# A change to a kernel

A Trainium2 kernel in raw Bass. Each change is traced through the code before it is run; then its result is given, and at the end why.

## The inputs

From the reference program:

~~~python
D_MODEL = 1024
BATCH = 1
SEQ = 256
DEPTH = 1
HEAD_DIM = 64
N_SWA_HEADS = 8
N_SWA_KV = 2
WINDOW = 128
BLOCK = 128
N_DSA_HEADS = 4
N_IDX_HEADS = 4
IDX_DIM = 64
TOPK_MAX = 256
N_MEM_HEADS = 4
MEM_LEN = 256
N_BRANCH = 3
D_FF = 4 * D_MODEL
ROPE_THETA = 10000.0
EPS = 1e-6
SWA_WIDTH = N_SWA_HEADS * HEAD_DIM
SWA_KV_WIDTH = N_SWA_KV * HEAD_DIM
DSA_WIDTH = N_DSA_HEADS * HEAD_DIM
MEM_WIDTH = N_MEM_HEADS * HEAD_DIM
IN_SPLITS = (SWA_WIDTH, SWA_KV_WIDTH, SWA_KV_WIDTH,
             DSA_WIDTH, HEAD_DIM, HEAD_DIM,
             N_IDX_HEADS * IDX_DIM, IDX_DIM, N_IDX_HEADS,
             MEM_WIDTH, N_BRANCH * D_MODEL)
D_IN = sum(IN_SPLITS)
DEPTH_2 = 2
N_A_LAYERS = DEPTH_2 // 2
N_B_LAYERS = DEPTH_2 - N_A_LAYERS
DN_ALPHA = (2.0 * DEPTH_2) ** 0.25
DN_BETA = (8.0 * DEPTH_2) ** -0.25
LN_EPS = 1e-5
FFN_DIM = int(math.ceil(8 * D_MODEL / 3 / 256)) * 256
SGU_HIDDEN = 4 * D_MODEL
SGU_HALF = SGU_HIDDEN // 2
SGU_GROUPS = 8
SGU_CHUNK = 128
N_HEADS = 16
def setup_inputs(seed=0):
    out = dict(first_inputs(seed))
    for name, value in second_inputs(seed + 1).items():
        if name != "x":
            out[name + "_2"] = value
    return out
def setup_inputs(seed=0):
    import zlib
    import numpy as np
    out = dict(_drawn_inputs(seed))
    spreads = {}
    factors = {'g_mix': 3.291,
     'b_gate': 8.0,
     'sinks': 23.624,
     'g_mem': 8.0,
     'g_mlp': 3.131,
     'g_final': 2.758,
     'rel_table_2': 4.062,
     'sgu_ln_g_2': 8.0,
     'sgu_ln_b_2': 51.02,
     'sgu_b_s_2': 4.737,
     'cmp_b1_2': 22.891}
    for name, (base, spread) in spreads.items():
        noise = np.random.default_rng([zlib.crc32(name.encode()), seed]).standard_normal(out[name].shape)
        drawn = base * np.exp(spread * noise) if base else spread * noise
        out[name] = jnp.asarray(drawn.astype(out[name].dtype))
    for name, factor in factors.items():
        out[name] = (out[name] * factor).astype(out[name].dtype)
    return out
~~~

## The kernel

This version passes the check below. Parts that the changes do not touch are left out, as marked.

~~~python
from contextlib import ExitStack
import numpy as np
import concourse.bass as bass
from concourse import mybir
F32 = mybir.dt.float32
I32 = mybir.dt.int32
BF16 = mybir.dt.bfloat16
F32R = mybir.dt.float32r
ACT = mybir.ActivationFunctionType
ALU = mybir.AluOpType
AX = mybir.AxisListType
P = 128
S = 256
NB = S // P
D = 1024
KT = D // P
HD = 64
UNIT = 2048
UC = UNIT // KT
# ... lines 20 to 27 stand in the diff
GONE = -3e38
RMS_EPS, LN_EPS = 1e-6, 1e-5
ALPHA = (2.0 * 2) ** 0.25
C_QS, C_KS, C_VS, C_QD, C_KD, C_VD, C_QI, C_KI, C_WI, C_QM, C_GATE = (
    0, 512, 640, 768, 1024, 1088, 1152, 1408, 1472, 1476, 1732)
N_PROJ = -(-C_GATE // UC)
N_IDX = 4
TOPK = min(256, S // 4)
T_QS, T_KS, T_QD, T_KD, T_QI, T_KI, T_QM, N_TURN = 0, 4, 5, 7, 8, 10, 11, 13
R_COLS = T_QM * P
MLP_CHUNKS = 4 * D // UC
FFN = 2816
FFN_CHUNKS = FFN // UC
# ... lines 41 to 46 left out
NH, NG = 16, 4
N_CMP = S // 16 - 1
CMP_KEYS = [sum(16 * n + 31 <= (b + 1) * P - 1 for n in range(N_CMP)) for b in range(NB)]
# ... lines 50 to 56 stand in the diff
TOK = {0: 3, 1: 5, 3: 8}
def plan_units():
    u = [("proj", i) for i in range(N_PROJ)] + [("memkv", i) for i in range(2)]
# ... lines 60 to 91 left out
def plan_tiles():
    names = []
    def norm(n):
        return [("n", n, b, h) for b in range(NB) for h in range(2)]
    def half_norm(n, b):
        return [("n", n, b, h) for h in range(2)]
# ... lines 98 to 100 left out
    def mix(steps):
        out = []
        for s in steps:
            if s[0] == "G":
                out += [("g", 2 * s[1] + s[2])]
# ... lines 106 to 113 stand in the diff
    names += mix(MIX1)
    names += [("mw", j) for j in range(KT // 2)] + [("mg", ft) for ft in range(KT)]
    names += norm(2)
# ... lines 117 to 137 left out
    held, out, turn = [0] * 8, {}, 0
    for seq, name in enumerate(names):
# ... lines 140 to 155 left out
        else:
            bank, turn = turn % 4, turn + 1
# ... lines 158 to 160 left out
UNITS = {name: i for i, name in enumerate(plan_units())}
SPLITS = dict(UNITS)
SPLIT_NAMES = list(SPLITS)
ORDER = plan_units()
GATES = 12
# ... lines 166 to 172 stand in the diff
        if name not in SPLITS:
            continue
# ... lines 175 to 196 left out
def split_free(name):
    q = SPLITS[name]
    held = [n for n in ORDER if n in SPLITS and SPLITS[n] < q and split_slot(SPLITS[n]) == split_slot(q)]
    return UNITS[held[-1]] + 1 if held else 0
def width(name):
# ... lines 202 to 208 stand in the diff
            9: ("w2", 3, FFN_CHUNKS - 1)}
ACC_NORM = {name: n for n, name in ACC_DONE.items()}
# ... lines 211 to 229 left out
def two_blocks(nc, t, out):
    ctx = ExitStack()
    with ctx:
        def sb(name, shape, dt=F32):
            return ctx.enter_context(nc.sbuf_tensor(name, shape, dt))
        def place(offset):
# ... lines 236 to 239 left out
        def sem(name):
            return ctx.enter_context(nc.semaphore(name))
        banks = [ctx.enter_context(nc.psum_tensor(f"bank{i}", [P, 512], F32)) for i in range(8)]
        acc = banks[4:8]
# ... lines 244 to 246 left out
        ring = sb("ring", [P, SLOTS, UNIT])
        resid = sb("resid", [P, NB, D])
        xn = sb("xn", [P, NB, D])
        hT_hi = sb("hT_hi", [P, KT, S], F32R)
        hT_lo = sb("hT_lo", [P, KT, S], F32R)
        act_out = sb("act_out", [P, 4, 512])
        gain_rows = sb("gain_rows", [P, 2, D])
        gain_bc, bias_bc = gain_rows[:, 0, :], gain_rows[:, 1, :]
        place(128)
        with nc.sbuf_tensor("shared_rows", [P, 3 * MLP_BODY * 512], F32) as shared_rows:
# ... lines 257 to 262 left out
        with nc.sbuf_tensor("arena", [P, ARENA], F32) as arena:
            pass
        two = sb("two", [P, 2, KT, S], F32R)
# ... lines 266 to 269 left out
        const = sb("const", [P, N_CONST])
        zeros = sb("zeros", [P, S])
        ones = sb("ones", [1, P])
        colv = sb("colv", [P, N_COLV])
# ... lines 274 to 276 left out
        stats = sb("stats", [P, NB, 4, 6])
        mv = sb("mv", [P, NB, 2])
        msq = sb("msq", [P, NB])
        sd = sb("sd", [P, NB])
        rstd = sb("rstd", [P, NB])
# ... lines 282 to 292 left out
        pos_i = sb("pos_i", [P, NB], I32)
        pos_f = sb("pos_f", [P, NB])
# ... lines 295 to 301 stand in the diff
            at[0] += n
            if len(shape) == 1:
                return a
            names = "abcd"[:len(shape)]
            return a.rearrange("p (%s) -> p %s" % (" ".join(names), " ".join(names)),
                               **{x: s for x, s in zip(names[:-1], shape[:-1])})
# ... lines 308 to 311 left out
        at = [0]
        memt = take(at, NB, D, of=shared_rows)
# ... lines 314 to 319 stand in the diff
        pc = take(at, NB, NH, 32, of=shared_rows)
        pcT = take(at, NG, S, of=shared_rows)
        at = [2 * KT * S]
# ... lines 323 to 326 left out
        at = [2 * KT * S]
        proj = take(at, NB, C_GATE)
# ... lines 329 to 338 left out
        both_hT = (hT_hi, hT_lo)
        both_two = (two[:, 0], two[:, 1])
        at = [0]
# ... lines 342 to 348 left out
        at = [0]
# ... lines 350 to 366 left out
        rel_dram = nc.dram_tensor("rel_scratch", (NH, P, N_REL), F32, kind="Internal")
# ... lines 368 to 371 left out
        row_valid = const[:, K_ROW:K_ROW + 1]
        arrived = [sem(f"arrived{i}") for i in range(SLOTS)]
        half_done = sem("half_done")
# ... lines 375 to 381 stand in the diff
        mem_in, ident_in, const_in, vec_in, rel_in, sink_ld, pos_in = (
            sem(n) for n in ("mem_in", "ident_in", "const_in", "vec_in", "rel_in", "sink_ld", "pos_in"))
        fills = sem("fills")
        gb_in = sem("gb_in")
        sgu_in = sem("sgu_in")
# ... lines 387 to 390 left out
        cols_ready = sem("cols_ready")
        var_ready, sd_ready, xn_ready = sem("var_ready"), sem("sd_ready"), sem("xn_ready")
        ht_rounded = sem("ht_rounded")
        angle_ready, trig_ready = sem("angle_ready"), sem("trig_ready")
# ... lines 395 to 416 left out
        def tile_ready(eng, name):
            eng.wait_ge(tile_done, TILES[name][2] + 1)
            return bank_of(name)
        def tile_copied(eng, name):
            eng.wait_ge(tile_read[TILES[name][0]], TILES[name][1] + 1)
        def frees(name):
            return tile_read[TILES[name][0]]
        def two_streams(cols):
            return cols.rearrange("p (t c) -> p c t", t=2)
# ... lines 426 to 435 left out
        def halves(q, n):
            place = split_slot(q)
            if place == EXTRA:
                return [r.rearrange("p k s -> p (k s)")[:, 0:n] for r in both_two]
            at = split_shift(q)
            return [split[:, place, part, at:at + n] for part in range(2)]
        def parts(name, k):
            return [r.rearrange("p (k c) -> p k c", k=k) for r in halves(SPLITS[name], width(name))]
        def chained(eng, step):
            count = [0]
            def link(ins):
                ins.then_inc(step, 1)
                count[0] += 1
                eng.wait_ge(step, count[0])
# ... lines 450 to 493 left out
        def pair_bank(i, p):
            return acc[(4 * i + p) % 3]
# ... lines 496 to 503 stand in the diff
                return w.rearrange("(r k p) c -> r p k c", p=P, k=2)[r]
            w_in = t["w_in"][0]
# ... lines 506 to 510 left out
            def source(name):
# ... lines 512 to 531 left out
            def load(name):
                u = UNITS[name]
                if u >= SLOTS:
                    sp.wait_ge(split_ready, AHEAD + SPLITS[ORDER[u - SLOTS]] + 1)
                if name[0] == "pdm":
                    for j, w in enumerate((t["w_proj_dsa"][0], t["w_proj_mem"][0])):
                        sp.dma_start(ring[:, u % SLOTS, j * D:(j + 1) * D].rearrange("p (k c) -> p k c", k=2),
                                     w.rearrange("(k p) c -> p k c", p=P)[:, :, name[1] * 512:(name[1] + 1) * 512]
                                     ).then_inc(arrived[u % SLOTS], 16)
                    return
                src = source(name)
                n = src.shape[1] * src.shape[2]
                dst = ring[:, u % SLOTS, 0:n].rearrange("p (k c) -> p k c", k=src.shape[1])
                sp.dma_start(dst, src).then_inc(arrived[u % SLOTS], 16)
# ... lines 546 to 548 left out
            def load_loop(first, turns, sources, between=None):
# ... lines 550 to 555 left out
                with sp.Fori(1, turns) as i:
                    for k, src in enumerate(sources):
                        s = (u + k) % SLOTS
                        view = src(i)
                        dst = ring[:, s, :].rearrange("p (k c) -> p k c", k=view.shape[1])
                        split = sp.snap(i * BODY + (AHEAD + q + k - SLOTS + 1))
                        sp.wait_ge(split_ready, split)
                        sp.dma_start(dst, view).then_inc(arrived[s], 16)
            def column(w, c):
                return lambda i: w[:, :, bass.ds(sp.snap(i * (c[0] * UC) + c[1] * UC), UC)]
            def rows(w, c):
                return lambda i: w[bass.ds(sp.snap(i * c[0] + c[1]), 1)].rearrange("r p k c -> (r p) k c")
            def second_cmp():
                sp.wait_ge(cmp_used, 1)
                load_cmp(1, 0)
                sp.wait_ge(tile_done, TILES[("cr", 0)][2] + 1)
                load_cmp(1, 1)
            def ffn(f):
# ... lines 574 to 576 left out
                for k in range(FFN_BODY):
                    body += [column(w1[f], (FFN_BODY, k + 1)), column(w3[f], (FFN_BODY, k + 1)),
                             rows(w2[f], (FFN_BODY, k))]
                load_loop(("w1", f, 1), (FFN_CHUNKS - 1) // FFN_BODY, body, second_cmp if f == 2 else None)
                load(("w2", f, FFN_CHUNKS - 1))
# ... lines 582 to 592 stand in the diff
            some("memkv", 2)
            some("gate", 12)
# ... lines 595 to 610 left out
            sp.wait_ge(unit_used, UNITS[("w2", 1, FFN_CHUNKS - 1)] + 1)
# ... lines 612 to 620 left out
            for b in range(NB):
                for h in range(2):
                    sp.wait_ge(xn_ready, 4 * 9 + 2 * b + h + 1)
                    sp.dma_start(out[0, b * P:(b + 1) * P, h * 512:(h + 1) * 512],
                                 resid[:, b, h * 512:(h + 1) * 512]).then_inc(stored, 16)
            sp.wait_ge(stored, 16 * 4)
        @block.tensor
        def _(pe):
            owed = [0]
            def mm(o, lhsT, rhs, start, stop):
                ins = pe.matmul(o, lhsT, rhs, start=start, stop=stop)
                return ins
            def settle(ins):
                if owed[0]:
                    ins.then_inc(unit_used, owed[0])
                    owed[0] = 0
            def open_tile(name):
                b, held, _ = TILES[name]
                if held:
                    pe.wait_ge(tile_read[b], held)
                return banks[b]
            def have(name):
                if name in SPLITS:
                    pe.wait_ge(split_ready, AHEAD + SPLITS[name] + 1)
                else:
                    u = UNITS[name]
                    pe.wait_ge(arrived[u % SLOTS], arrival(u))
            def turn(o, a, n=P):
                return pe.transpose(o, a, ident[0:n, 0:n])
            def passes(k, last):
                return ((0, 0, k == 0, False), (0, 1, False, False), (1, 0, False, k == last))
            def up_T_split(o, unit, c0, n, norm=None, act=both_hT):
                for k in range(KT):
                    if norm is not None:
                        normed(norm, NB - 1, k)
                    for w, a, start, stop in passes(k, KT - 1):
                        ins = mm(o, unit[w][:, k, c0:c0 + n], two_streams(act[a][:, k, :]), start, stop)
# ... lines 658 to 669 stand in the diff
                        ins = mm(o, act[a][:, k, b * P:(b + 1) * P], two_streams(unit[w][:, k, 0:n]), start,
                                 stop)
                        if start:
                            settle(ins)
                return ins
# ... lines 675 to 693 left out
            def down_last(before, last, n):
                units = [before]
                def add(u, b, h, ks=range(2)):
                    unit, act = units[u]
# ... lines 698 to 706 left out
                add(1, 0, 0).then_inc(half_done, 1)
                add(1, 0, 1).then_inc(half_done, 1)
                add(0, 1, 0)
                add(1, 1, 0).then_inc(half_done, 1)
                add(0, 1, 1).then_inc(unit_used, 1)
                for h in range(2):
                    if n < 9:
                        turn_rows(n, 0, h)
# ... lines 715 to 721 stand in the diff
                    ins = turn(o[:, k * P:(k + 1) * P], rows[:, b, (h * 4 + k) * P:(h * 4 + k + 1) * P])
                    if k == 0:
                        settle(ins)
                ins.then_inc(tile_done, 1)
# ... lines 726 to 729 left out
            def down_all(kind, n):
                def unit(i):
# ... lines 732 to 735 left out
                for i in range(2):
                    down_split(*unit(i), opens=i == 0)
                down_last(unit(2), lambda: unit(3), n)
# ... lines 739 to 782 stand in the diff
                up_T_split(o[:, 0:S], parts(("memkv", 0), KT), f * P, P, None if f else 1, both_two).then_inc(tile_done, 1)
            owed[0] += 1
            have(("memkv", 1))
            for b in range(NB):
                o = open_tile(("mv", b))
                up_tok_split(o[:, 0:S], parts(("memkv", 1), KT), S, b, None, both_two).then_inc(tile_done, 1)
            owed[0] += 1
            def gate(i, f):
                have(("gate", i))
                o = open_tile(("g", 2 * i + f))
                up_T_split(o[:, 0:S], parts(("gate", i), KT), f * P, P).then_inc(tile_done, 1)
# ... lines 794 to 796 left out
            for i in range(-(-N_TURN // 2)):
                o = open_tile(("turn", i))
                for j in range(2 * i, min(2 * i + 2, N_TURN)):
                    for b in range(NB):
                        src = roped[:, b, j * P:(j + 1) * P] if j < T_QM else \
# ... lines 802 to 807 left out
                tile_copied(pe, ("turn", i))
            tile_copied(pe, ("mk", 1))
            tile_copied(pe, ("mv", 1))
# ... lines 811 to 816 left out
                tiles = [open_pair(("I", 2 * half + a)) for a in range(2)]
# ... lines 818 to 1301 left out
            unit, rows = wo(1)
# ... lines 1303 to 1305 left out
            down_half(unit, rows, 1).then_inc(unit_used, 1)
            pair_values(N_PAIR - 1)
            down_last(wo(2), lambda: wo(3), 8)
            ffn(3)
# ... lines 1310 to 1324 stand in the diff
                free = split_free(name) if i is None else i * BODY + (u - SPLIT + 1)
                act.wait_ge(arrived[u % SLOTS], (0 if i is None else i * (16 * BODY // SLOTS)) + arrival(u))
                if i is not None or free:
                    act.wait_ge(unit_used, free)
                if name == ("wout", 3):
                    act.wait_ge(unit_used, UNITS[("pdm", 1)] + 1)
                elif name == ("so", 7):
                    act.wait_ge(hid_ready, MLP_CHUNKS + FFN_CHUNKS + 8)
                act.activation(halves(q if i is None else q + BODY, n)[0], ring[:, u % SLOTS, 0:n],
                               ACT.Copy).then_inc(hi_ready, 1)
            def round_next(name, k):
                round_unit(ORDER[UNITS[name] + k])
            def deviation(n, b):
                act.wait_ge(var_ready, NB * n + b + 1)
# ... lines 1339 to 1378 stand in the diff
                deviation(n, 0)
                round_turned(n, 0)
                if between:
                    round_unit(between)
                deviation(n, 1)
                if after:
                    after()
                round_turned(n, 1)
            def copy_tile(name, dst, cols=S):
                o = tile_ready(act, name)
                act.activation(dst, o[:, 0:cols], ACT.Copy).then_inc(frees(name), 1)
            def copy_streams(name, dst, cols=S, scale=1.0):
                o = tile_ready(act, name)
                act.activation(in_order(dst), from_streams(o[:, 0:cols]), ACT.Copy, scale=scale).then_inc(frees(name), 1)
# ... lines 1393 to 1417 stand in the diff
            for b in range(NB):
                copy_streams(("mv", b), vm[:, b, :])
            round_unit(("gate", 2))
            def gate(i, f):
                f += 2 * i
                o = tile_ready(act, ("g", f))
# ... lines 1424 to 1429 stand in the diff
                copy_tile(("turn", i), qkT[:, 2 * i:2 * i + n, :].rearrange("p a s -> p (a s)"), n * S)
            gate(0, 1)
# ... lines 1432 to 1441 left out
            def copy_probs(n):
                tiles = attention(n)
                for p in range(4):
# ... lines 1445 to 1448 left out
                    dst = probT[:, (4 * n + p) % 4].rearrange("p a k q -> p a (k q)")[:, :, 0:w]
                    src = o[:, :].rearrange("p (a s) -> p a s", a=2)[:, :, 0:w]
                    act.activation(dst, src, ACT.Copy).then_inc(frees(("T", n, p)), 1)
            def copy_out(n):
                act.wait_ge(pv_done, 4 * n + 4)
                dst, src = out_place(n, 0)
                act.activation(dst, src, ACT.Copy).then_inc(o_rounded, 1)
# ... lines 1456 to 1728 left out
        def _(dve):
            link = chained(dve, dve_step)
            dve.sem_inc(split_ready, AHEAD)
            def angles():
                dve.wait_ge(const_in, 16)
# ... lines 1734 to 1751 left out
                dve.tensor_scalar(ang[:, 3], ang[:, 1], -1.0, float(np.pi / 2), ALU.mult, ALU.add).then_inc(angle_ready, 1)
            def low_unit(name, i=None, offset=0):
                u, q = UNITS[name] + offset, SPLITS[name] + offset
                dve.wait_ge(hi_ready, (0 if i is None else i * BODY) + (q + 1))
                if i is None and ORDER[u - 1] in BY_POOL:
                    dve.wait_ge(split_ready, AHEAD + q)
                n = width(name)
                hi, lo = halves(q if i is None else q + BODY, n)
# ... lines 1760 to 1809 stand in the diff
                else:
                    dve.wait_ge(half_done, 3 * (n - 2) + 2 * b + h + 1)
                r = resid[:, b, h * 512:(h + 1) * 512].rearrange("p (t c) -> p t c", t=2)
# ... lines 1813 to 1816 left out
            def add(n, b, h):
                add_rows(n, b, h)
                add_stats(b, h)
            def finish(n, b):
# ... lines 1821 to 1825 left out
                ins.then_inc(var_ready, 1)
                if b == 0:
                    dve.wait_ge(gb_in, gain_loads(n))
                dst = xn if n == 2 else resid
                for h in range(2):
                    cols = slice(h * 512, (h + 1) * 512)
# ... lines 1832 to 1834 left out
                    else:
                        if h == 0:
                            dve.wait_ge(var_ready, NB * n + b + 1)
                        link(dve.scalar_tensor_tensor(out=d, in0=r, scalar=mv[:, b, 0:1], in1=gain_bc[:, cols],
                                                      op0=ALU.subtract, op1=ALU.mult))
                    if h == 0:
                        dve.wait_ge(sd_ready, NB * n + b + 1)
# ... lines 1842 to 1847 left out
                    ins.then_inc(xn_ready, 1)
            def low_turned(n, b, h):
                name = ("n", n, b, h)
# ... lines 1851 to 1858 stand in the diff
                finish(n, 0)
                add_rows(n, 1, 0)
                if n < 9:
                    low_turned(n, 0, 0)
                add_stats(1, 0)
                if n < 9:
                    low_turned(n, 0, 1)
                add(n, 1, 1)
                finish(n, 1)
# ... lines 1868 to 1891 stand in the diff
                v = proj[:, :, c0:c0 + nh * HD].rearrange("p b (h e) -> p b h e", e=HD)
                x1, x2 = v[:, :, :, 0:32], v[:, :, :, 32:64]
                sin, cos = (trig[:, i].unsqueeze(2).to_broadcast([P, NB, nh, 32]) for i in range(2))
# ... lines 1895 to 2382 left out
        def _(pool):
            link = chained(pool, pool_step)
            def low_unit(name):
                q, u = SPLITS[name], UNITS[name]
                hi, lo = halves(q, UNIT)
                pool.wait_ge(hi_ready, q + 1)
                pool.wait_ge(split_ready, AHEAD + q)
                pool.tensor_tensor(lo, ring[:, u % SLOTS, :], hi.bitcast(F32), ALU.subtract).then_inc(split_ready, 1)
# ... lines 2391 to 2394 left out
            def load_rows(n):
                if n > 2:
                    pool.wait_ge(xn_ready, 4 * n)
                if n < 4:
                    row = t["g_mlp"][0] if n == 2 else t["g_final"]
                    pool.dma_start(gain_bc, row.partition_broadcast(P)).then_inc(gb_in, 16)
                else:
                    l, j = (n - 4) // 3, (n - 4) % 3
                    pool.dma_start(gain_bc, t["ln_g_2"][l, j].partition_broadcast(P)).then_inc(gb_in, 16)
                    pool.dma_start(bias_bc, t["ln_b_2"][l, j].partition_broadcast(P)).then_inc(gb_in, 16)
# ... lines 2405 to 2410 stand in the diff
            for ft in range(KT):
                pool.wait_ge(gated_parts, ft + 1)
                link(pool.tensor_tensor(gate_tile(ft), gate_tile(ft), gate_tile(8 + ft), ALU.add))
                pool.tensor_tensor(gate_tile(ft), gate_tile(ft), gate_tile(16 + ft), ALU.add).then_inc(merged_raw, 1)
# ... lines 2415 to 2422 left out
            rows = rel_dram.ap().rearrange("h (r i) n -> (h r) i n", r=P // NH)
# ... lines 2424 to 2439 left out
            pool.dma_start(sgu_g, t["sgu_ln_g_2"][0].partition_broadcast(P)).then_inc(sgu_in, 16)
            chunk_of_first(6)
            pool.dma_start(sgu_b, t["sgu_ln_b_2"][0].partition_broadcast(P)).then_inc(sgu_in, 16)
# ... lines 2443 to 2474 left out
    consts = np.zeros((P, N_CONST), np.float32)
# ... lines 2476 to 2495 left out
    consts, onehot = shape_constants()
# ... lines 2497 to 2505 left out
~~~

## The check

Each version is built for the chip and then run in the instruction-level simulator with its race detector on. The run must end, and the outputs must be finite and agree with the reference within bounds. A version can fail by a data race, a semaphore race, a deadlock, NaN or inf, wrong values, a read of memory that it has not written, or a refusal by the build. The simulator fills memory that was never written with NaN and refuses most reads of bytes that still belong to an earlier tile.

## Change 1, to the kernel above

~~~diff
--- before.py
+++ after.py
@@ -20,8 +20,9 @@
 SLOTS = 3
 SPLIT = 3
 AHEAD = SLOTS - 1
-WARM_FIRST = 6
-WARM_START = 12
+WARM_START = 9
+WARM_TURN = 3
+WARM_FIRST = 4
 PROBS = 4
 BODY = 6
 NEG = -1e30
@@ -50,7 +51,7 @@
 N_REL = 2 * P + P - 1
 N_FFN = 4
 MLP_BODY, FFN_BODY = 3, 2
-V_GMIX, V_GMEM, V_GMLP, V_GFIN, V_LNG, V_LNB, V_BG, N_VEC = 0, 1, 2, 3, 4, 10, 16, 19
+V_BG, N_VEC = 0, 3
 V_B1, V_PE, N_COLV = KT * N_VEC, KT * N_VEC + 4, KT * N_VEC + 4 + 32
 K_ID, K_SWA, K_CAUSAL, K_FREQ, K_ROW, N_CONST = 0, 128, 384, 640, 672, 673
 KV_ORDER = (3, 5, 0, 1, 2, 4)
@@ -106,8 +107,9 @@
             elif s[0] == "T":
                 out += [("T", s[1], p) for p in range(4)]
         return out
-    names += half_norm(0, 0) + [("vec",)] + half_norm(0, 1)
-    names += [("p", i, b) for i in range(5) for b in range(NB)] + norm(1)
+    names += half_norm(0, 0) + [("p", 0, 0)] + half_norm(0, 1) + [("p", 1, 0), ("p", 0, 1), ("p", 1, 1)]
+    names += [("p", i, b) for i in range(2, 4) for b in range(NB)]
+    names += half_norm(1, 0) + [("p", 4, 0)] + half_norm(1, 1) + [("p", 4, 1), ("vec",)]
     names += [("p", i, b) for i in range(5, N_PROJ) for b in range(NB)]
     names += [("mk", f) for f in range(2)] + [("mv", b) for b in range(NB)]
     names += [("g", 0)] + [("turn", i) for i in range(-(-N_TURN // 2))] + [("g", 1)]
@@ -166,7 +168,7 @@
 EXTRA = SPLIT
 LAST = {("wout", 3), ("md", MLP_CHUNKS - 1), ("so", 7), ("wo", 3)} | {("w2", f, FFN_CHUNKS - 1) for f in range(N_FFN)}
 SECOND = {("w3", 0, 0), ("sv", 1), ("w3", 1, 0), ("kv", 5), ("q", 0), ("w3", 3, 0)}
-BY_POOL = SECOND | {("pdm", 1)}
+BY_POOL = SECOND | {("pdm", 1), ("proj", 0)}
 def plan_split_slots():
     slots, turn = [], 0
     for name in ORDER:
@@ -202,7 +204,7 @@
     return KT * (3 * NH if name == ("qg", 0) else UC)
 def arrival(u):
     held = [ORDER[j][0] for j in range(u % SLOTS, u + 1, SLOTS)]
-    return 16 * (len(held) + held.count("pdm"))
+    return 16 * (len(held) + held.count("pdm") + (u % SLOTS == UNITS[("proj", 0)]))
 TILES = plan_tiles()
 ACC_DONE = {2: ("wout", 3), 3: ("md", MLP_CHUNKS - 1), 4: ("w2", 0, FFN_CHUNKS - 1), 5: ("so", 7),
             6: ("w2", 1, FFN_CHUNKS - 1), 7: ("w2", 2, FFN_CHUNKS - 1), 8: ("wo", 3),
@@ -295,7 +297,6 @@
         trig = sb("trig", [P, 2, NB, 32])
         ang = sb("ang", [P, 4, NB, 32])
         probT = act_out[:].rearrange("p a (x k q) -> p a x k q", x=2, k=2)
-        hT_tmp = act_out[:].rearrange("p a (x s) -> p (a x) s", x=2)
         def take(at, *shape, of=None):
             n = int(np.prod(shape))
             a = (arena if of is None else of)[:, at[0]:at[0] + n]
@@ -314,6 +315,7 @@
         vec_rows = take(at, D, of=shared_rows)[0:N_VEC]
         pe_rows = take(at, P, of=shared_rows)[0:32]
         b1_rows = take(at, P, of=shared_rows)[0:4]
+        g_mix_row = take(at, D, of=shared_rows)[0:1]
         roped = take([0], NB, R_COLS, of=shared_rows)
         rel = [xn_flat.rearrange("p (h s) -> p h s", s=S), take([0], NH // 2, S, of=shared_rows)]
         at = [NH // 2 * S]
@@ -375,7 +377,9 @@
         unit_used = sem("unit_used")
         hi_ready = sem("hi_ready")
         split_ready = sem("split_ready")
-        hT_rounded, hT_ready = sem("hT_rounded"), sem("hT_ready")
+        hT_rounded = sem("hT_rounded")
+        first_hi, first_lo = sem("first_hi"), sem("first_lo")
+        g_mix_in, g_mix_ready, g_mem_in = sem("g_mix_in"), sem("g_mix_ready"), sem("g_mem_in")
         tile_done = sem("tile_done")
         tile_read = [sem(f"tile_read{i}") for i in range(8)]
         x_in = [sem(f"x_in{b}") for b in range(NB)]
@@ -496,8 +500,11 @@
         block = ctx.enter_context(nc.Block())
         @block.sync
         def _(sp):
-            for b in range(NB):
-                sp.dma_start(resid[:, b, :], t["x"][0, b * P:(b + 1) * P, :]).then_inc(x_in[b], 16)
+            def load_x(b, h):
+                sp.dma_start(resid[:, b, h * 512:(h + 1) * 512], t["x"][0, b * P:(b + 1) * P, h * 512:(h + 1) * 512]
+                             ).then_inc(x_in[b], 16)
+            for h in range(2):
+                load_x(0, h)
             def up(w, c0, n=UC):
                 return w.rearrange("(k p) c -> p k c", p=P)[:, :, c0:c0 + n]
             def down(w, r):
@@ -582,11 +589,19 @@
             def some(kind, n):
                 for i in range(n):
                     load((kind, i))
-            load(("proj", 0))
-            sp.wait_ge(vec_in, 16 * 9)
-            sp.dma_start(const[:, P:N_CONST], t["consts"][:, P:N_CONST]).then_inc(const_in, 16)
+            def load_first(h):
+                dst = ring[:, 0, h * 4 * UC:(h + 1) * 4 * UC].rearrange("p (k c) -> p k c", k=4)
+                sp.dma_start(dst, source(("proj", 0))[:, 4 * h:4 * h + 4, :]).then_inc(arrived[0], 16)
+            load_first(0)
+            load_first(1)
+            for h in range(2):
+                load_x(1, h)
             load(("proj", 1))
             load(("proj", 2))
+            sp.dma_start(const[:, P:N_CONST], t["consts"][:, P:N_CONST]).then_inc(const_in, 16)
+            sp.dma_start(vec_rows, t["b_gate"].rearrange("a (r d) -> (a r) d", d=D)).then_inc(vec_in, 16)
+            sp.dma_start(b1_rows, t["cmp_b1_2"].rearrange("s (m p) -> (s m) p", p=P)).then_inc(vec_in, 16)
+            sp.dma_start(pe_rows, t["cmp_pe_2"].rearrange("s (j o) d -> (s j) (o d)", o=2)).then_inc(vec_in, 16)
             sp.dma_start(memt, t["mem"][0].rearrange("(b p) d -> p b d", p=P)).then_inc(mem_in, 16)
             for i in range(3, N_PROJ):
                 load(("proj", i))
@@ -658,12 +673,13 @@
                         if start:
                             settle(ins)
                 return ins
-            def up_tok_split(o, unit, n, b, norm=None, act=both_hT, turns=None, hidden=None):
+            def up_tok_split(o, unit, n, b, norm=None, act=both_hT, turns=None, turned_rows=1,
+                             hidden=None):
                 for k in range(KT):
                     if norm is not None:
                         normed(norm, b, k)
                     if turns is not None and k in (4, 6):
-                        turn_rows(turns, 1, (k - 4) // 2)
+                        turn_rows(turns, turned_rows, (k - 4) // 2)
                     if hidden is not None and k == 6:
                         hidden(0)
                     for w, a, start, stop in passes(k, KT - 1):
@@ -715,7 +731,7 @@
                     ins = add(1, 1, 1, (h,))
                 ins.then_inc(unit_used, 1)
             def turn_rows(n, b, h):
-                rows = xn if n == 2 else resid
+                rows = xn if n <= 2 else resid
                 pe.wait_ge(xn_ready, 4 * n + 2 * b + h + 1)
                 o = open_tile(("n", n, b, h))
                 for k in range(4):
@@ -739,44 +755,61 @@
             def keep_warm(n):
                 nil = zeros[:, :].bitcast(BF16)
                 for _ in range(n):
-                    settle(mm(acc[0][:, :], nil[:, 0:P], nil[:, 0:512], True, True))
-            def norm(n, b):
-                pe.wait_ge(xn_ready, 4 * n + 2 * b + 2)
-                for h in range(2):
-                    o = open_tile(("n", n, b, h))
-                    for k in range(4):
-                        ins = turn(o[:, k * P:(k + 1) * P], xn[:, b, (h * 4 + k) * P:(h * 4 + k + 1) * P])
-                        if k == 0:
-                            settle(ins)
-                    ins.then_inc(tile_done, 1)
+                    settle(mm(acc[2][:, :], nil[:, 0:P], nil[:, 0:512], True, True))
             def normed(n, b, k):
                 if k % 4 == 0:
-                    if n < 2:
-                        pe.wait_ge(hT_ready, 4 * n + 2 * b + k // 4 + 1)
-                    else:
-                        tile_copied(pe, ("n", n, b, k // 4))
+                    tile_copied(pe, ("n", n, b, k // 4))
+            def spread_gain():
+                pe.wait_ge(g_mix_in, 16)
+                for h in range(2):
+                    settle(mm(acc[h][:, :], ones[:, :], g_mix_row[:, h * 512:(h + 1) * 512], True, True
+                              ).then_inc(g_mix_ready, 1))
+            def proj_unit(i, b, norm=None, **extra):
+                have(("proj", i))
+                n = min(UC, C_GATE - i * UC)
+                o = open_tile(("p", i, b))
+                up_tok_split(o[:, 0:n], parts(("proj", i), KT), n, b, norm, **extra).then_inc(tile_done, 1)
+                owed[0] += b
+            def first_unit(b):
+                unit = parts(("proj", 0), KT)
+                o = open_tile(("p", 0, b))
+                rows = slice(b * P, (b + 1) * P)
+                for h in range(2):
+                    ks = range(4 * h, 4 * h + 4)
+                    pe.wait_ge(first_hi, h + 1)
+                    pe.wait_ge(hT_rounded, 2 * b + h + 1)
+                    for k in ks:
+                        mm(o[:, 0:UC], hT_hi[:, k, rows], two_streams(unit[0][:, k, :]), k == 0, False)
+                    pe.wait_ge(first_lo, h + 1)
+                    for k in ks:
+                        mm(o[:, 0:UC], hT_hi[:, k, rows], two_streams(unit[1][:, k, :]), False, False)
+                    tile_copied(pe, ("n", 0, b, h))
+                    for k in ks:
+                        ins = mm(o[:, 0:UC], hT_lo[:, k, rows], two_streams(unit[0][:, k, :]), False, k == KT - 1)
+                ins.then_inc(tile_done, 1)
+                owed[0] += b
             pe.wait_ge(fills, 1)
             keep_warm(WARM_START)
+            spread_gain()
+            keep_warm(WARM_TURN)
             pe.wait_ge(ident_in, 16)
-            norm(0, 0)
-            pe.wait_ge(vec_in, 16 * 9)
-            o = open_tile(("vec",))
-            for k in range(KT):
-                turn(o[:, k * N_VEC:(k + 1) * N_VEC], vec_rows[:, k * P:(k + 1) * P], N_VEC)
-            turn(o[:, V_B1:V_B1 + 4], b1_rows, 4)
-            turn(o[:, V_PE:V_PE + 32], pe_rows, 32).then_inc(tile_done, 1)
-            norm(0, 1)
+            for h in range(2):
+                turn_rows(0, 0, h)
             keep_warm(WARM_FIRST)
-            for i in range(N_PROJ):
-                have(("proj", i))
+            first_unit(0)
+            proj_unit(1, 0, turns=0)
+            first_unit(1)
+            proj_unit(1, 1)
+            for i in range(2, N_PROJ):
                 for b in range(NB):
-                    o = open_tile(("p", i, b))
-                    n = min(UC, C_GATE - i * UC)
-                    up_tok_split(o[:, 0:n], parts(("proj", i), KT), n, b, None if i else 0).then_inc(tile_done, 1)
-                owed[0] += 1
+                    proj_unit(i, b, turns=1 if i == 4 else None, turned_rows=b)
                 if i == 4:
-                    for b in range(NB):
-                        norm(1, b)
+                    pe.wait_ge(vec_in, 16 * 3)
+                    o = open_tile(("vec",))
+                    for k in range(KT):
+                        settle(turn(o[:, k * N_VEC:(k + 1) * N_VEC], vec_rows[:, k * P:(k + 1) * P], N_VEC))
+                    turn(o[:, V_B1:V_B1 + 4], b1_rows, 4)
+                    turn(o[:, V_PE:V_PE + 32], pe_rows, 32).then_inc(tile_done, 1)
             have(("memkv", 0))
             for f in range(2):
                 o = open_tile(("mk", f))
@@ -1310,15 +1343,8 @@
         @block.scalar
         def _(act):
             link = chained(act, act_step)
+            act.dma_start(g_mix_row, t["g_mix"]).then_inc(g_mix_in, 16)
             act.dma_start(const[:, 0:P], t["consts"][:, 0:P]).then_inc(ident_in, 16)
-            for row, n, src in ((V_GMIX, 1, t["g_mix"]), (V_GMEM, 1, t["g_mem"]), (V_GMLP, 1, t["g_mlp"]),
-                                (V_GFIN, 1, t["g_final"].rearrange("(a d) -> a d", a=1)),
-                                (V_LNG, 6, t["ln_g_2"].rearrange("l n d -> (l n) d")),
-                                (V_LNB, 6, t["ln_b_2"].rearrange("l n d -> (l n) d")),
-                                (V_BG, 3, t["b_gate"].rearrange("a (r d) -> (a r) d", d=D))):
-                act.dma_start(vec_rows[row:row + n, :], src).then_inc(vec_in, 16)
-            act.dma_start(b1_rows, t["cmp_b1_2"].rearrange("s (m p) -> (s m) p", p=P)).then_inc(vec_in, 16)
-            act.dma_start(pe_rows, t["cmp_pe_2"].rearrange("s (j o) d -> (s j) (o d)", o=2)).then_inc(vec_in, 16)
             def round_unit(name, i=None, offset=0):
                 u, q = UNITS[name] + offset, SPLITS[name] + offset
                 n = width(name)
@@ -1339,40 +1365,13 @@
                 src = msq[:, b:b + 1] if n < 4 else mv[:, b, 1:2]
                 act.activation(sd[:, b:b + 1], src, ACT.Sqrt,
                                bias=eps[:, 0:1] if n < 4 else eps[:, 1:2]).then_inc(sd_ready, 1)
-            def gain(n, b, h):
-                if n == 1 and b == 0:
-                    act.wait_ge(hT_ready, 4)
-                name = ("n", n, b, h)
-                o = tile_ready(act, name)
-                for k in range(4):
-                    kt = 4 * h + k
-                    g = colv[:, kt * N_VEC + n:kt * N_VEC + n + 1]
-                    bias = colv[:, kt * N_VEC + V_LNB + n - 4:kt * N_VEC + V_LNB + n - 3] if n >= 4 else zeros[:, 0:1]
-                    ins = act.activation(hT_tmp[:, kt, b * P:(b + 1) * P], o[:, k * P:(k + 1) * P], ACT.Identity,
-                                         bias=bias, scale=g)
-                ins.then_inc(frees(name), 1)
-            def round_half(n, b, h):
-                hi = both_two[0] if n == 1 else hT_hi
-                tile_copied(act, ("n", n, b, h))
-                act.activation(hi[:, 4 * h:4 * h + 4, b * P:(b + 1) * P], hT_tmp[:, 4 * h:4 * h + 4, b * P:(b + 1) * P],
-                               ACT.Copy).then_inc(hT_rounded, 1)
-            def turned(n, between=None):
-                gain(n, 0, 0)
-                round_half(n, 0, 0)
-                gain(n, 0, 1)
-                round_half(n, 0, 1)
-                if n:
-                    gain(n, 1, 0)
-                round_half(n, 1, 0)
-                if between:
-                    between()
-                round_half(n, 1, 1)
             def load_table(func):
                 act.activation(table[:], eps[:, 0:1], func)
             def round_turned(n, b):
+                hi = two[:, 0] if n == 1 else hT_hi
                 for h in range(2):
                     o = tile_ready(act, ("n", n, b, h))
-                    act.activation(hT_hi[:, 4 * h:4 * h + 4, b * P:(b + 1) * P],
+                    act.activation(hi[:, 4 * h:4 * h + 4, b * P:(b + 1) * P],
                                    o[:, :].rearrange("p (k s) -> p k s", k=4), ACT.Copy).then_inc(hT_rounded, 1)
             def norm(n, between, after=None):
                 load_table(ACT.Sqrt)
@@ -1393,25 +1392,38 @@
             act.wait_ge(fills, 1)
             load_table(ACT.Sqrt)
             deviation(0, 0)
+            def round_first(h):
+                hi, _ = halves(0, UNIT)
+                cols = slice(h * 4 * UC, (h + 1) * 4 * UC)
+                act.wait_ge(arrived[0], 16 * (h + 1))
+                act.activation(hi[:, cols], ring[:, 0, cols], ACT.Copy).then_inc(first_hi, 1)
+            def copy_proj(i, b):
+                n = min(UC, C_GATE - i * UC)
+                copy_streams(("p", i, b), proj[:, b, i * UC:i * UC + n], n)
+            round_first(0)
+            round_turned(0, 0)
+            round_first(1)
+            round_unit(("proj", 1))
             deviation(0, 1)
-            round_unit(("proj", 0))
-            act.wait_ge(cols_ready, 1)
-            turned(0, lambda: round_unit(("proj", 1)))
+            copy_proj(0, 0)
             round_unit(("proj", 2))
-            ahead = ORDER[3:]
-            for i in range(N_PROJ):
-                n = min(UC, C_GATE - i * UC)
+            round_turned(0, 1)
+            copy_proj(1, 0)
+            copy_proj(0, 1)
+            round_unit(("proj", 3))
+            copy_proj(1, 1)
+            act.wait_ge(angle_ready, 1)
+            act.activation(trig[:], ang[:, 2:4], ACT.Sin).then_inc(trig_ready, 1)
+            round_unit(("proj", 4))
+            for b in range(NB):
+                deviation(1, b)
+            ahead = ORDER[5:]
+            for i in range(2, N_PROJ):
                 for b in range(NB):
-                    copy_streams(("p", i, b), proj[:, b, i * UC:i * UC + n], n)
-                if i == 1:
-                    act.wait_ge(angle_ready, 1)
-                    act.activation(trig[:], ang[:, 2:4], ACT.Sin).then_inc(trig_ready, 1)
-                if i == 4:
-                    turned(1)
+                    if i == 4:
+                        round_turned(1, b)
+                    copy_proj(i, b)
                 round_unit(ahead.pop(0))
-                if i == 2:
-                    deviation(1, 0)
-                    deviation(1, 1)
             for f in range(2):
                 copy_streams(("mk", f), kmT[:, f, :])
             round_unit(ahead.pop(0))
@@ -1424,6 +1436,7 @@
                 row = (f % 8) * N_VEC + V_BG + f // 8
                 act.activation(in_order(gate_tile(f)), from_streams(o[:, 0:S]), ACT.Tanh, scale=0.5,
                                bias=colv[:, row:row + 1]).then_inc(frees(("g", f)), 1)
+            act.wait_ge(cols_ready, 1)
             gate(0, 0)
             for i in range(-(-N_TURN // 2)):
                 n = min(2, N_TURN - 2 * i)
@@ -1760,50 +1773,30 @@
                 dve.tensor_tensor(lo, ring[:, u % SLOTS, 0:n], hi.bitcast(F32), ALU.subtract).then_inc(split_ready, 1)
             def low_next(name, k):
                 low_unit(ORDER[UNITS[name] + k])
-            def norm_rows(n):
+            def rows_deviation(n, b):
                 src = memt if n == 1 else resid
-                if n == 1:
-                    dve.wait_ge(mem_in, 16)
-                for b in range(NB):
+                for h in range(2):
                     if n == 0:
-                        dve.wait_ge(x_in[b], 16)
-                    for h in range(2):
-                        ins = dve.bn_stats(stats[:, b, h, :], src[:, b, h * 512:(h + 1) * 512])
-                    link(ins)
-                    link(dve.bn_aggr(mv[:, b, :], stats[:, b, 0:2, :]))
-                    dve.scalar_tensor_tensor(out=msq[:, b:b + 1], in0=mv[:, b, 0:1], scalar=mv[:, b, 0:1],
-                                             in1=mv[:, b, 1:2], op0=ALU.mult, op1=ALU.add).then_inc(var_ready, 1)
-                    dve.wait_ge(sd_ready, NB * n + b + 1)
-                    link(dve.reciprocal(rstd[:, b:b + 1], sd[:, b:b + 1]))
-                    if n == 1 and b == 0:
-                        for bb in range(NB):
-                            for h in range(2):
-                                dve.wait_ge(tile_done, TILES[("n", 0, bb, h)][2] + 1)
-                    dve.tensor_scalar(xn[:, b, :], src[:, b, :], rstd[:, b:b + 1], None, ALU.mult).then_inc(xn_ready, 2)
-            def norm_turned(n):
-                hi, lo = both_two if n == 1 else both_hT
-                def gain(h):
-                    name = ("n", n, 1, h)
-                    o = tile_ready(dve, name)
-                    for k in range(4):
-                        kt = 4 * h + k
-                        g = colv[:, kt * N_VEC + n:kt * N_VEC + n + 1]
-                        ins = dve.tensor_scalar(hT_tmp[:, kt, P:S], o[:, k * P:(k + 1) * P], g, None, ALU.mult)
-                    ins.then_inc(frees(name), 1)
-                def low(b, h):
-                    cols, ks = slice(b * P, (b + 1) * P), slice(4 * h, 4 * h + 4)
-                    if b and (h or n == 0):
-                        tile_copied(dve, ("n", n, 1, h))
-                    dve.wait_ge(hT_rounded, 2 * NB * n + 2 * b + h + 1)
-                    dve.tensor_tensor(lo[:, ks, cols], hT_tmp[:, ks, cols], hi[:, ks, cols].bitcast(F32),
-                                      ALU.subtract).then_inc(hT_ready, 1)
-                low(0, 0)
-                if n == 0:
-                    gain(0)
-                low(0, 1)
-                gain(1)
-                low(1, 0)
-                low(1, 1)
+                        dve.wait_ge(x_in[b], 16 * (h + 1))
+                    ins = dve.bn_stats(stats[:, b, h, :], src[:, b, h * 512:(h + 1) * 512])
+                link(ins)
+                link(dve.bn_aggr(mv[:, b, :], stats[:, b, 0:2, :]))
+                dve.scalar_tensor_tensor(out=msq[:, b:b + 1], in0=mv[:, b, 0:1], scalar=mv[:, b, 0:1],
+                                         in1=mv[:, b, 1:2], op0=ALU.mult, op1=ALU.add).then_inc(var_ready, 1)
+            def scale_rows(n, b):
+                dve.wait_ge(sd_ready, NB * n + b + 1)
+                link(dve.reciprocal(rstd[:, b:b + 1], sd[:, b:b + 1]))
+                for h in range(2):
+                    cols = slice(h * 512, (h + 1) * 512)
+                    if n == 0:
+                        dve.wait_ge(g_mix_ready, h + 1)
+                    dve.scalar_tensor_tensor(out=xn[:, b, cols], in0=(memt if n else resid)[:, b, cols],
+                                             scalar=rstd[:, b:b + 1], in1=gain_bc[:, cols] if n else acc[h][:, :],
+                                             op0=ALU.mult, op1=ALU.mult).then_inc(xn_ready, 1)
+            def first_low():
+                dve.wait_ge(first_hi, 1)
+                hi, lo = (r[:, 0:4 * UC] for r in halves(0, UNIT))
+                dve.tensor_tensor(lo, ring[:, 0, 0:4 * UC], hi.bitcast(F32), ALU.subtract).then_inc(first_lo, 1)
             def add_rows(n, b, h):
                 if b and h:
                     dve.wait_ge(unit_used, UNITS[ACC_DONE[n]] + 1)
@@ -1851,8 +1844,9 @@
                 dve.wait_ge(hT_rounded, 4 * n + 2 * b + h + 1)
                 o = tile_ready(dve, name)
                 place = (slice(None), slice(4 * h, 4 * h + 4), slice(b * P, (b + 1) * P))
-                dve.tensor_tensor(hT_lo[place], o[:, :].rearrange("p (k s) -> p k s", k=4),
-                                  hT_hi[place].bitcast(F32), ALU.subtract).then_inc(frees(name), 1)
+                hi, lo = (two[:, 0], two[:, 1]) if n == 1 else (hT_hi, hT_lo)
+                dve.tensor_tensor(lo[place], o[:, :].rearrange("p (k s) -> p k s", k=4),
+                                  hi[place].bitcast(F32), ALU.subtract).then_inc(frees(name), 1)
             def norm(n):
                 add(n, 0, 0)
                 add(n, 0, 1)
@@ -1868,24 +1862,41 @@
                 if n < 9:
                     for h in range(2):
                         low_turned(n, 1, h)
-            norm_rows(0)
+            rows_deviation(0, 0)
+            scale_rows(0, 0)
+            first_low()
+            for h in range(2):
+                low_turned(0, 0, h)
+            rows_deviation(0, 1)
+            low_unit(("proj", 1))
+            scale_rows(0, 1)
+            for h in range(2):
+                low_turned(0, 1, h)
+            low_unit(("proj", 2))
+            angles()
+            low_unit(("proj", 3))
+            dve.wait_ge(mem_in, 16)
+            rows_deviation(1, 0)
+            low_unit(("proj", 4))
+            dve.wait_ge(g_mem_in, 16)
+            for bb in range(NB):
+                for h in range(2):
+                    dve.wait_ge(tile_done, TILES[("n", 0, bb, h)][2] + 1)
+            scale_rows(1, 0)
+            rows_deviation(1, 1)
+            scale_rows(1, 1)
+            low_unit(("proj", 5))
+            for h in range(2):
+                low_turned(1, 0, h)
+            low_unit(("proj", 6))
+            for h in range(2):
+                low_turned(1, 1, h)
             o = tile_ready(dve, ("vec",))
             dve.tensor_copy(colv[:], o[:, 0:N_COLV]).then_inc(frees(("vec",)), 1)
             tile_copied(dve, ("vec",))
-            half_bias = colv[:, 0:KT * N_VEC].rearrange("p (k v) -> p k v", v=N_VEC)[:, :, V_BG:V_BG + 3]
+            half_bias = colv[:, 0:KT * N_VEC]
             link(dve.tensor_scalar(half_bias, half_bias, 0.5, None, ALU.mult))
             dve.sem_inc(cols_ready, 1)
-            low_unit(("proj", 0))
-            norm_turned(0)
-            low_unit(("proj", 1))
-            low_unit(("proj", 2))
-            angles()
-            low_unit(("proj", 3))
-            low_unit(("proj", 4))
-            low_unit(("proj", 5))
-            norm_rows(1)
-            low_unit(("proj", 6))
-            norm_turned(1)
             low_unit(("memkv", 0))
             dve.wait_ge(trig_ready, 1)
             def rope(c0, nh, places):
@@ -2405,6 +2416,13 @@
             pool.dma_start(pos_i[:], t["positions"].rearrange("a (b p) -> p (a b)", p=P),
                            allow_slow_non_contiguous=True).then_inc(pos_in, 16)
             pool.dma_start(sinks[:], t["sinks"].partition_broadcast(P)).then_inc(sink_ld, 16)
+            pool.wait_ge(first_hi, 2)
+            pool.wait_ge(first_lo, 1)
+            hi, lo = (r[:, 4 * UC:UNIT] for r in halves(0, UNIT))
+            pool.tensor_tensor(lo, ring[:, 0, 4 * UC:UNIT], hi.bitcast(F32), ALU.subtract).then_inc(first_lo, 1)
+            pool.wait_ge(first_lo, 2)
+            pool.sem_inc(split_ready, 1)
+            pool.dma_start(gain_bc, t["g_mem"][0].partition_broadcast(P)).then_inc(g_mem_in, 16)
             pool.wait_ge(tile_done, TILES[("T", 3, 3)][2] + 1)
             load_rows(2)
             low_unit(("pdm", 1))
~~~

### Trace

1. Hunks in order.
   - Constants: warm counts; `N_VEC` becomes 3.
   - `plan_tiles`: `n` and `p` tiles are reordered over banks 0-3, and `vec` moves behind p41.
   - `BY_POOL` gains `("proj", 0)`; `arrival` counts one extra DMA for slot 0.
   - `hT_tmp` goes; `g_mix_row` is added in `shared_rows`.
   - Semaphores: `hT_ready` goes; `first_hi`, `first_lo`, `g_mix_in`, `g_mix_ready` and `g_mem_in` come.
   - SP: x in four half loads on `x_in[b]`; proj 0 in two halves on `arrived[0]`; const and vec loads move.
   - PE: `turned_rows`, `spread_gain` into acc[0] and acc[1], `first_unit`, `proj_unit`, `vec` after unit 4.
   - ACT: `gain`, `round_half` and `turned` go; `round_first` replaces `round_unit(("proj", 0))`; new order.
   - DVE: `norm_rows` splits into `rows_deviation` and `scale_rows`; `norm_turned` goes, and `low_turned` serves n = 0 and 1 too; `first_low` comes; new order.
   - Pool: second half of the proj 0 low part, then the `gain_bc` load.

2. Does the tile plan match PE? The plan from zero gives n000 bank 0, n001 bank 1, p00 bank 2, n010 bank 3, n011 bank 0, p10 bank 1, p01 bank 2, p11 bank 3. PE completes n000, n001, p00; then `proj_unit(1, 0, turns=0)` opens p10 in bank 1, turns n010 and n011 at k = 4 and 6, and finishes p10. The completion order equals the plan. The early opening of p10 waits for the read of n001 only, which needs neither later turn. A middle trip: p40 in bank 2, n100 and n101 in banks 0 and 1; p41 opens bank 1 after n101 is read, and the turns n110 and n111 go to banks 3 and 0. `vec` follows p41 in both lists.

3. Space and operands. `memt` takes 2048 columns, `vec_rows` 1024, `pe_rows` and `b1_rows` 128 each, `g_mix_row` 1024: 4352 against `3 * MLP_BODY * 512` = 4608. `scale_rows` for n = 0 takes one tensor from PSUM (`acc[h]`) and one from SBUF, and the Trainium skill's PSUM page allows one PSUM tensor input on VectorE. The gain is written by `spread_gain` before `g_mix_ready` reaches h + 1. Warm matmuls use acc[2], another bank.

4. Can partial DMA waits pass early? `load_x(0, 0)` and `load_x(0, 1)` both increment `x_in[0]`, and DVE waits `16 * (h + 1)`. The same holds for `load_first` and `arrived[0]` at `16 * (h + 1)`. No wait separates the pairs on SP. The Trainium skill's DMA page states that two DMAs in flight on one semaphore can fill the first count with the second one's completions. So a wait for 16 does not prove that half 0 landed. This is a genuine weakness. Whether the detector treats two DMAs of one queue as ordered is not shown, so it stays open as a possible semaphore race.

5. The proj 0 split. `round_first` writes the high part and increments `first_hi`, not `hi_ready`. `first_low` raises `first_lo` to 1; Pool waits for 1, raises it to 2, waits for 2, and then does `pool.sem_inc(split_ready, 1)`, giving AHEAD + 1 = 3. Thus `split_ready` is replaced for unit 0. Is `hi_ready` replaced too? The only printed increment is in `round_unit`: `ACT.Copy).then_inc(hi_ready, 1)`. The old code called it for proj 0 and the new code does not. No line of the diff adds a `sem_inc(hi_ready, ...)`.

6. Who waits on `hi_ready`? DVE `low_unit` waits for `q + 1`, with q = SPLITS[name], and that line is unchanged. For proj 1 it needs 2, for proj 2 it needs 3, for proj 3 it needs 4, for proj 4 it needs 5. After rounding proj k the count is now k rather than k + 1. So each `low_unit` for proj k waits until ACT has rounded proj k + 1. A one-unit delay is harmless only if ACT can reach that next rounding while DVE is held.

7. First trips. ACT rounds proj 1 (count 1), does `deviation(0, 1)`, which DVE's `rows_deviation(0, 1)` has already fed, copies p00 and rounds proj 2 (count 2). DVE's `low_unit(("proj", 1))` passes at 2, and `split_ready` becomes 4. PE gets p10, turns n010 and n011 once `scale_rows(0, 1)` has run, and does p01.
   ACT then rounds proj 3: its split slot held proj 0, so it needs `unit_used` at 1, settled at the start of p11, which needs only proj 1. Count 3. DVE's `low_unit(("proj", 2))` passes, `split_ready` 5, then `angles()`.

8. Middle trip. DVE stands at `low_unit(("proj", 3))`, needing 4. ACT copies p11, gets `angle_ready`, does the Sin and `round_unit(("proj", 4))`, which needs `unit_used` 2, settled at the first matmul of p20; p20 needs `split_ready` AHEAD + 2 + 1 = 5, which holds. Count 4. DVE's proj 3 passes. Still no stop.

9. Last trip. DVE next runs `dve.wait_ge(mem_in, 16)`, `rows_deviation(1, 0)`, which makes `var_ready` 3 (after 1 and 2 for n = 0), and then `low_unit(("proj", 4))`, waiting for `hi_ready` at 5. ACT after proj 4 runs `for b in range(NB): deviation(1, b)`. `deviation(1, 0)` waits for `NB * 1 + 0 + 1` = 3 and passes. `deviation(1, 1)` waits for 4.
   The fourth increment comes from `rows_deviation(1, 1)`, which in DVE's order stands after `low_unit(("proj", 4))` and `scale_rows(1, 0)`. The fifth `hi_ready` increment would come from rounding proj 5, which stands after `deviation(1, 1)` and the copies of p20 and p21 on ACT. DVE waits for ACT and ACT waits for DVE.

10. Can another line supply the missing count? All ACT lines from the head of its block to this point are printed or in the diff, and only `round_unit` increments `hi_ready`. A hidden preload would already have put the old counts ahead of their q + 1 waits, where proj 0's rounding gave exactly 1. Pool's added lines raise `first_lo`, `split_ready` and `g_mem_in` only. Nothing closes the cycle.

11. Other places, briefly. `gain_bc` is loaded for g_mem under `g_mem_in`, and `load_rows(2)` overwrites it only after tile ("T", 3, 3) is done, long after `scale_rows(1, 1)`. The overwrite of `xn` in `scale_rows(1, 0)` waits for all four n = 0 turns. `cols_ready` now precedes `gate(0, 0)` on ACT. These close.

12. Weighing. The circular wait between `low_unit(("proj", 4))` at `hi_ready` 5 and `deviation(1, 1)` at `var_ready` 4 follows on every schedule. The shared-semaphore half loads are met earlier but are only possibly reported. The forecast is a hang early in the kernel, with the partial DMA waits as the second candidate.

Verdict before the run: it deadlocks (chance of passing: 4 in 100).

### Result

The version failed with a semaphore race.

~~~text
SemaphoreRace: DVE (I-10871) waits for semaphore $122 x_in0 >= 16, which can be met by SP (I-52) (incremented it to 16) and also by SP (I-53) (incremented it to 32): on hardware the wait may pass after either.
~~~

## Trying a fix

Step 4 found this: I-52 and I-53 are the two `load_x(0, h)` DMAs on `x_in0` that the DVE wait at 16 confuses. Each half needs its own semaphore, as do proj 0's halves on `arrived[0]`; the `hi_ready` gap of steps 5 to 9 needs its increment.

~~~diff
--- before.py
+++ after.py
@@ -205,5 +205,5 @@
 def arrival(u):
     held = [ORDER[j][0] for j in range(u % SLOTS, u + 1, SLOTS)]
-    return 16 * (len(held) + held.count("pdm") + (u % SLOTS == UNITS[("proj", 0)]))
+    return 16 * (len(held) + held.count("pdm"))
 TILES = plan_tiles()
 ACC_DONE = {2: ("wout", 3), 3: ("md", MLP_CHUNKS - 1), 4: ("w2", 0, FFN_CHUNKS - 1), 5: ("so", 7),
@@ -379,9 +379,9 @@
         split_ready = sem("split_ready")
         hT_rounded = sem("hT_rounded")
-        first_hi, first_lo = sem("first_hi"), sem("first_lo")
+        first_in, first_hi, first_lo = sem("first_in"), sem("first_hi"), sem("first_lo")
         g_mix_in, g_mix_ready, g_mem_in = sem("g_mix_in"), sem("g_mix_ready"), sem("g_mem_in")
         tile_done = sem("tile_done")
         tile_read = [sem(f"tile_read{i}") for i in range(8)]
-        x_in = [sem(f"x_in{b}") for b in range(NB)]
+        x_in = [[sem(f"x_in{b}_{h}") for h in range(2)] for b in range(NB)]
         mem_in, ident_in, const_in, vec_in, rel_in, sink_ld, pos_in = (
             sem(n) for n in ("mem_in", "ident_in", "const_in", "vec_in", "rel_in", "sink_ld", "pos_in"))
@@ -503,5 +503,5 @@
             def load_x(b, h):
                 sp.dma_start(resid[:, b, h * 512:(h + 1) * 512], t["x"][0, b * P:(b + 1) * P, h * 512:(h + 1) * 512]
-                             ).then_inc(x_in[b], 16)
+                             ).then_inc(x_in[b][h], 16)
             for h in range(2):
                 load_x(0, h)
@@ -592,5 +592,5 @@
             def load_first(h):
                 dst = ring[:, 0, h * 4 * UC:(h + 1) * 4 * UC].rearrange("p (k c) -> p k c", k=4)
-                sp.dma_start(dst, source(("proj", 0))[:, 4 * h:4 * h + 4, :]).then_inc(arrived[0], 16)
+                sp.dma_start(dst, source(("proj", 0))[:, 4 * h:4 * h + 4, :]).then_inc((first_in, arrived[0])[h], 16)
             load_first(0)
             load_first(1)
@@ -777,5 +777,5 @@
                 for h in range(2):
                     ks = range(4 * h, 4 * h + 4)
-                    pe.wait_ge(first_hi, h + 1)
+                    pe.wait_ge((first_hi, hi_ready)[h], 1)
                     pe.wait_ge(hT_rounded, 2 * b + h + 1)
                     for k in ks:
@@ -1396,6 +1396,6 @@
                 hi, _ = halves(0, UNIT)
                 cols = slice(h * 4 * UC, (h + 1) * 4 * UC)
-                act.wait_ge(arrived[0], 16 * (h + 1))
-                act.activation(hi[:, cols], ring[:, 0, cols], ACT.Copy).then_inc(first_hi, 1)
+                act.wait_ge((first_in, arrived[0])[h], 16)
+                act.activation(hi[:, cols], ring[:, 0, cols], ACT.Copy).then_inc((first_hi, hi_ready)[h], 1)
             def copy_proj(i, b):
                 n = min(UC, C_GATE - i * UC)
@@ -1778,5 +1778,5 @@
                 for h in range(2):
                     if n == 0:
-                        dve.wait_ge(x_in[b], 16 * (h + 1))
+                        dve.wait_ge(x_in[b][h], 16)
                     ins = dve.bn_stats(stats[:, b, h, :], src[:, b, h * 512:(h + 1) * 512])
                 link(ins)
@@ -2417,5 +2417,5 @@
                            allow_slow_non_contiguous=True).then_inc(pos_in, 16)
             pool.dma_start(sinks[:], t["sinks"].partition_broadcast(P)).then_inc(sink_ld, 16)
-            pool.wait_ge(first_hi, 2)
+            pool.wait_ge(hi_ready, 1)
             pool.wait_ge(first_lo, 1)
             hi, lo = (r[:, 4 * UC:UNIT] for r in halves(0, UNIT))
~~~

Each half load now has a semaphore that no other load can fill early; proj 0's second half keeps `arrived[0]`, so the old `arrival` count holds. Its rounding raises `hi_ready` to 1, so `low_unit(("proj", 4))` passes at 5, before `deviation(1, 1)`. Three more semaphores are used. The risk is a left-out user of `x_in`, or another fault hidden in the reordered start; the printed waits close, so a pass is likelier than not. Chance of passing: 77 in 100.

The patched version passed the check.

The run confirms that this version ends cleanly with one semaphore per half load; the patched version was not run on a chip. The patch cures the reported race, keeps the half loads and the split of proj 0, and adds no wait. The sentence before the patch that each half needs its own semaphore is too strict: one semaphore waited for at the full 32 before the first read would also be safe, but no half could then be used before both had landed. The `first_in` and `hi_ready` hunks were not tested alone, so the run does not prove that each was needed.

## Why change 1 failed

The deciding rule is in the Trainium skill's DMA page: DMAs in flight on one semaphore can fill the first count early, and issue order on one queue does not order completion. Among DMAs on one semaphore, an increment that a wait does not count is safe only when it is ordered after that wait or after the increments that it counts. The second half load was ordered after neither.

The second fault has its own rule: where a new path replaces a step that raised a counting semaphore, it has to supply that step's increment, or the later waits have to be lowered to match; otherwise each later wait on the count passes one increment late.

Before the change, each x block came by one DMA on its own semaphore, waited for at 16, and `round_unit(("proj", 0))` raised `hi_ready`.

A chip would be exposed to the race too (not run): `bn_stats` could read part of half 0 of `resid` before that part lands, and the skill page records stale data seen on trn2 in this situation.

The trace in hindsight. Step 4 reached the right lines and numbers but stopped at "Whether the detector treats two DMAs of one queue as ordered is not shown, so it stays open". Yet the page it cited says that completion is not FIFO per issuing engine and that nothing orders DMAs across the 16 engines. With no wait between the two `load_x` calls, the race followed from the code. Step 12 then ranked it below the hang, although it called these waits "met earlier".

The second fault, in steps 5 to 9, recounts correctly from the printed lines, but the hang was not seen in a run, since the race was reported first. The patched version restores the count with `.then_inc((first_hi, hi_ready)[h], 1)`, so rounding proj 4 brings `hi_ready` to 5 before the deviations, and that run ended.

To carry over. When several DMAs raise one semaphore, check every wait below the full total: unless each later DMA is issued after that wait, or after the full count of the DMAs that the wait counts has arrived, a partial count names no particular transfer, even on one queue.
